# Start-up schedule of the K/V and first Q blocks: weight and h load order, slab splitting between the scalar and vector engines, and K-transpose placement

A Trainium2 kernel in raw Bass, reviewed for correctness before it was run.

## The reference

~~~python
import math
import jax, jax.numpy as jnp
from jax import lax
import numpy as np
D_MODEL = 2048
BATCH = 1
SEQ = 256
DEPTH = 2
CHUNK = 64
N_MIXERS = 2
N_ATTN_LAYERS = (DEPTH + 1) // 2
N_SGU_LAYERS = DEPTH // 2
HEAD_DIM = 64
N_HEADS = D_MODEL // HEAD_DIM
N_KV_HEADS = 4
GROUP = N_HEADS // N_KV_HEADS
Q_WIDTH = N_HEADS * HEAD_DIM
KV_WIDTH = N_KV_HEADS * HEAD_DIM
QKV_WIDTH = Q_WIDTH + 2 * KV_WIDTH
WINDOW = 128
WINDOW_CHUNKS = WINDOW // CHUNK
BAND = WINDOW_CHUNKS * CHUNK
ROT_DIM = HEAD_DIM // 4
ROPE_THETA = 500000.0
NEG_INF = -1e30
SGU_BLOCK = 128
SGU_WIDTH = D_MODEL
SGU_GROUPS = 8
SGU_GROUP_DIM = SGU_WIDTH // SGU_GROUPS
D_FF = 4 * D_MODEL
NORM_EPS = 1e-6
POS_OFFSET_MAX = 65536
kernel_name = "hybrid_swa_sink_gmlp_trunk"
def rms_norm(x, g):
    xf = x.astype(jnp.float32)
    y = xf * lax.rsqrt(jnp.mean(xf * xf, axis=-1, keepdims=True) + NORM_EPS)
    return (y * g.astype(jnp.float32)).astype(x.dtype)
def partial_rotary(t, cos, sin):
    half = ROT_DIM // 2
    tr = t[..., :ROT_DIM].astype(jnp.float32)
    t1, t2 = tr[..., :half], tr[..., half:]
    rot = jnp.concatenate([t1 * cos - t2 * sin, t2 * cos + t1 * sin], axis=-1)
    return jnp.concatenate([rot.astype(t.dtype), t[..., ROT_DIM:]], axis=-1)
def chunk_band(t):
    parts = []
    for s in range(WINDOW_CHUNKS - 1, -1, -1):
        if s == 0:
            parts.append(t)
        else:
            pad = [(0, 0), (s, 0)] + [(0, 0)] * (t.ndim - 2)
            parts.append(jnp.pad(t[:, :-s], pad))
    return jnp.concatenate(parts, axis=2)
def sliding_window_sink_attention(h, positions, w_qkv, w_o, sinks):
    B, S, _ = h.shape
    n_chunks = S // CHUNK
    qkv = h @ w_qkv
    q = qkv[..., :Q_WIDTH].reshape(B, S, N_HEADS, HEAD_DIM)
    k = qkv[..., Q_WIDTH:Q_WIDTH + KV_WIDTH].reshape(B, S, N_KV_HEADS, HEAD_DIM)
    v = qkv[..., Q_WIDTH + KV_WIDTH:].reshape(B, S, N_KV_HEADS, HEAD_DIM)
    inv_freq = ROPE_THETA ** (-jnp.arange(0, ROT_DIM, 2, dtype=jnp.float32) / ROT_DIM)
    ang = positions.astype(jnp.float32)[..., None] * inv_freq
    cos = jnp.cos(ang)[:, :, None, :]
    sin = jnp.sin(ang)[:, :, None, :]
    q = partial_rotary(q, cos, sin)
    k = partial_rotary(k, cos, sin)
    q = q.reshape(B, n_chunks, CHUNK, N_KV_HEADS, GROUP, HEAD_DIM).astype(jnp.float32)
    kb = chunk_band(k.reshape(B, n_chunks, CHUNK, N_KV_HEADS, HEAD_DIM)).astype(jnp.float32)
    vb = chunk_band(v.reshape(B, n_chunks, CHUNK, N_KV_HEADS, HEAD_DIM)).astype(jnp.float32)
    shift_j = (WINDOW_CHUNKS - 1) - jnp.arange(BAND) // CHUNK
    valid = jnp.arange(n_chunks)[:, None] >= shift_j[None, :]
    scale = 1.0 / math.sqrt(HEAD_DIM)
    scores = jnp.einsum('bcqkgd,bcjkd->bckgqj', q, kb) * scale
    scores = jnp.where(valid[None, :, None, None, None, :], scores, NEG_INF)
    sink = sinks.astype(jnp.float32).reshape(1, 1, N_KV_HEADS, GROUP, 1, 1)
    m = jnp.maximum(jnp.max(scores, axis=-1, keepdims=True), sink)
    p = jnp.exp(scores - m)
    probs = p / (jnp.sum(p, axis=-1, keepdims=True) + jnp.exp(sink - m))
    o = jnp.einsum('bckgqj,bcjkd->bcqkgd', probs, vb)
    o = o.reshape(B, S, Q_WIDTH).astype(h.dtype)
    return o @ w_o
def chunked_spatial_gating(h, w_in, ln_g, ln_b, w_s, b_s):
    B, S, _ = h.shape
    z = jax.nn.gelu(h @ w_in)
    u, v = z[..., :SGU_WIDTH], z[..., SGU_WIDTH:]
    vf = v.astype(jnp.float32)
    mu = jnp.mean(vf, axis=-1, keepdims=True)
    var = jnp.mean(jnp.square(vf - mu), axis=-1, keepdims=True)
    vn = (vf - mu) * lax.rsqrt(var + NORM_EPS) * ln_g.astype(jnp.float32) + ln_b.astype(jnp.float32)
    vn = vn.reshape(B, S // SGU_BLOCK, SGU_BLOCK, SGU_GROUPS, SGU_GROUP_DIM)
    cidx = jnp.arange(SGU_BLOCK) // CHUNK
    mask = cidx[None, :] <= cidx[:, None]
    ws = jnp.where(mask[None], w_s.astype(jnp.float32), 0.0)
    sv = jnp.einsum('gij,bnjgc->bnigc', ws, vn) + b_s.astype(jnp.float32).T[:, :, None]
    gated = u.astype(jnp.float32) * sv.reshape(B, S, SGU_WIDTH)
    return gated.astype(h.dtype) @ w_out_placeholder_guard(w_s, gated) if False else None
def w_out_placeholder_guard(a, b):
    return a
def sgu_mixer(h, w_in, ln_g, ln_b, w_s, b_s, w_out):
    B, S, _ = h.shape
    z = jax.nn.gelu(h @ w_in)
    u, v = z[..., :SGU_WIDTH], z[..., SGU_WIDTH:]
    vf = v.astype(jnp.float32)
    mu = jnp.mean(vf, axis=-1, keepdims=True)
    var = jnp.mean(jnp.square(vf - mu), axis=-1, keepdims=True)
    vn = (vf - mu) * lax.rsqrt(var + NORM_EPS) * ln_g.astype(jnp.float32) + ln_b.astype(jnp.float32)
    vn = vn.reshape(B, S // SGU_BLOCK, SGU_BLOCK, SGU_GROUPS, SGU_GROUP_DIM)
    cidx = jnp.arange(SGU_BLOCK) // CHUNK
    mask = cidx[None, :] <= cidx[:, None]
    ws = jnp.where(mask[None], w_s.astype(jnp.float32), 0.0)
    sv = jnp.einsum('gij,bnjgc->bnigc', ws, vn) + b_s.astype(jnp.float32).T[:, :, None]
    gated = u.astype(jnp.float32) * sv.reshape(B, S, SGU_WIDTH)
    return gated.astype(h.dtype) @ w_out
def squared_relu_mlp(h, w_up, w_down):
    return jnp.square(jax.nn.relu(h @ w_up)) @ w_down
def setup_inputs(seed: int = 0) -> dict:
    key = jax.random.key(seed)
    ks = jax.random.split(key, 16)
    f32 = jnp.float32
    x = jax.random.normal(ks[0], (BATCH, SEQ, D_MODEL), f32)
    offsets = jax.random.randint(ks[1], (BATCH, 1), 0, POS_OFFSET_MAX, dtype=jnp.int32)
    positions = offsets + jnp.arange(SEQ, dtype=jnp.int32)[None, :]
    norm_gains = 1.0 + 0.05 * jax.random.normal(ks[2], (DEPTH, 4, D_MODEL), f32)
    attn_w_qkv = jax.random.normal(ks[3], (N_ATTN_LAYERS, D_MODEL, QKV_WIDTH), f32) * D_MODEL ** -0.5
    attn_w_o = jax.random.normal(ks[4], (N_ATTN_LAYERS, Q_WIDTH, D_MODEL), f32) * Q_WIDTH ** -0.5
    attn_sinks = jax.random.normal(ks[5], (N_ATTN_LAYERS, N_HEADS), f32)
    sgu_w_in = jax.random.normal(ks[6], (N_SGU_LAYERS, D_MODEL, 2 * SGU_WIDTH), f32) * D_MODEL ** -0.5
    sgu_ln_g = 1.0 + 0.05 * jax.random.normal(ks[7], (N_SGU_LAYERS, SGU_WIDTH), f32)
    sgu_ln_b = 0.02 * jax.random.normal(ks[8], (N_SGU_LAYERS, SGU_WIDTH), f32)
    sgu_w_s = jax.random.normal(ks[9], (N_SGU_LAYERS, SGU_GROUPS, SGU_BLOCK, SGU_BLOCK), f32) * SGU_BLOCK ** -0.5
    sgu_b_s = 0.1 * jax.random.normal(ks[10], (N_SGU_LAYERS, SGU_GROUPS, SGU_BLOCK), f32)
    sgu_w_out = jax.random.normal(ks[11], (N_SGU_LAYERS, SGU_WIDTH, D_MODEL), f32) * SGU_WIDTH ** -0.5
    mlp_w_up = jax.random.normal(ks[12], (DEPTH, D_MODEL, D_FF), f32) * D_MODEL ** -0.5
    mlp_w_down = jax.random.normal(ks[13], (DEPTH, D_FF, D_MODEL), f32) * D_FF ** -0.5
    return {"x": x, "positions": positions, "norm_gains": norm_gains,
            "attn_w_qkv": attn_w_qkv, "attn_w_o": attn_w_o, "attn_sinks": attn_sinks,
            "sgu_w_in": sgu_w_in, "sgu_ln_g": sgu_ln_g, "sgu_ln_b": sgu_ln_b,
            "sgu_w_s": sgu_w_s, "sgu_b_s": sgu_b_s, "sgu_w_out": sgu_w_out,
            "mlp_w_up": mlp_w_up, "mlp_w_down": mlp_w_down}
def reference(x, positions, norm_gains, attn_w_qkv, attn_w_o, attn_sinks,
              sgu_w_in, sgu_ln_g, sgu_ln_b, sgu_w_s, sgu_b_s, sgu_w_out,
              mlp_w_up, mlp_w_down):
    h = x
    for i in range(DEPTH):
        g = norm_gains[i]
        j = i // N_MIXERS
        a = rms_norm(h, g[0])
        if i % N_MIXERS == 0:
            a = sliding_window_sink_attention(a, positions, attn_w_qkv[j], attn_w_o[j], attn_sinks[j])
        else:
            a = sgu_mixer(a, sgu_w_in[j], sgu_ln_g[j], sgu_ln_b[j], sgu_w_s[j], sgu_b_s[j], sgu_w_out[j])
        h = h + rms_norm(a, g[1])
        c = squared_relu_mlp(rms_norm(h, g[2]), mlp_w_up[i], mlp_w_down[i])
        h = h + rms_norm(c, g[3])
    return h
_drawn_inputs = setup_inputs
def setup_inputs(seed=0):
    import zlib
    import numpy as np
    out = dict(_drawn_inputs(seed))
    spreads = {}
    factors = {'attn_sinks': 6.809, 'sgu_ln_b': 5.769}
    for name, (base, spread) in spreads.items():
        noise = np.random.default_rng([zlib.crc32(name.encode()), seed]).standard_normal(out[name].shape)
        drawn = base * np.exp(spread * noise) if base else spread * noise
        out[name] = __import__('jax').numpy.asarray(drawn.astype(out[name].dtype))
    for name, factor in factors.items():
        out[name] = (out[name] * factor).astype(out[name].dtype)
    return out
~~~

## The kernel before

This version passed the check below.

Parts that the change does not touch are left out, as marked.

~~~python
import math
from contextlib import ExitStack, contextmanager
import numpy as np
import concourse.bass as bass
from concourse import mybir
F32 = mybir.dt.float32
F32R = mybir.dt.float32r
I32 = mybir.dt.int32
ALU = mybir.AluOpType
ACT = mybir.ActivationFunctionType
AX_X = mybir.AxisListType.X
P = 128
SEQ = 256
TOK = SEQ // P
D = 2048
KB = D // P
COL = 512
NB = D // COL
SLAB_KB = 2
SLAB = SLAB_KB * COL
RAW_SLOTS = 4
SLOTS = 8
LEAD = 3
PAIRS = KB // SLAB_KB // 2
QUARTERS = 4
HEADS, HD, KVH = 32, 64, 4
GROUP = HEADS // KVH
PAIRED = GROUP // 2
CHUNK = 64
ROT = HD // 4
HALF = ROT // 2
THETA = 500000.0
SG = 8
SGD = D // SG
EPS = 1e-6
SCALE = 1.0 / math.sqrt(HD)
UNIT = [(0, 0), (1, 0), (2, 0), (0, 1), (1, 1), (2, 1), (3, 0), (3, 1)]
UNITS = len(UNIT)
X_PARTS = [(0,), (1,)] + [(2 * i, 2 * i + 1) for i in range(1, KB // SLAB_KB)]
HALVED = 4
H_PARTS = [(t, part) for part in range(2) for t in range(TOK)]
B_KV, B_Q, B_WO = 0, 1, 5
B_MLP0 = B_WO + NB
B_V = B_MLP0 + 2 * NB * QUARTERS
B_U, B_OUT = B_V + NB, B_V + 2 * NB
B_MLP1 = B_V + 3 * NB
BLOCKS = B_MLP1 + 2 * NB * QUARTERS
T_MLP0 = UNITS
T_V = T_MLP0
T_U = T_V + UNITS
T_MLP1 = T_U + UNITS
TWO_PI = 2 * math.pi
# ... lines 53 to 55 left out
ROUNDER = 1.5 * 2.0 ** 23
PI_MAX = float(np.nextafter(np.float32(math.pi), np.float32(0)))
# ... lines 58 to 71 left out
def trunk(nc, x, x_first_in, x_cols, pos_cols, gains, w_qkv, w_o, sinks, w_in, ln_g, ln_b, w_s_turned, b_s_cols, w_out,
          w_up, w_down, out):
    ctx = ExitStack()
    with ctx:
        def sb(name, shape, dt=F32):
            return ctx.enter_context(nc.sbuf_tensor(name, shape, dt))
        def bank(name):
            return ctx.enter_context(nc.psum_tensor(name, [P, COL], F32))
        def sem(name):
            return ctx.enter_context(nc.semaphore(name))
# ... lines 82 to 140 left out
        scores = ctx.enter_context(nc.psum_tensor("scores", [P, 2, COL], F32))
# ... lines 142 to 144 left out
        junk = ob[1]
        x_landed = [sem(f"x_landed{i}") for i in range(len(X_PARTS))]
        h_landed = [sem(f"h_landed{i}") for i in range(len(H_PARTS))]
        part_landed = [sem(f"part_landed{i}") for i in range(HALVED)]
        x_hi = sem("x_hi")
        x_lo = sem("x_lo")
        part_hi = sem("part_hi")
        part_lo = sem("part_lo")
        pos_landed = sem("pos_landed")
# ... lines 154 to 211 left out
        def product_done(eng, blk, t):
            if t == 0:
                eng.wait_ge(half_done, blk + 1)
            else:
                eng.wait_ge(slab_used, (blk + 1) * (2 * PAIRS))
        def up_index(layer, q, j):
            return (layer * QUARTERS + q) * NB + j
# ... lines 219 to 224 left out
        def slab_ahead(blk, i):
            i = i + 2 * LEAD
            return (blk, i) if i < 2 * PAIRS else (blk + 1, i - 2 * PAIRS)
        @block.sync
        def _(sp):
# ... lines 230 to 235 left out
            def load_half(kb):
                i, k = kb // SLAB_KB, kb % SLAB_KB
                sp.dma_start(w_raw[:, i, k * COL:(k + 1) * COL], w_qkv[0][kb * P:(kb + 1) * P, D:D + COL]
                             ).then_inc(slab_landed[i] if k else part_landed[i], 16)
            def load_h(n):
                t, part = H_PARTS[n]
                f = slice(part * D // 2, (part + 1) * D // 2)
                sp.dma_start(h[:, t, f], x[0].rearrange("(t p) n -> p t n", p=P)[:, t, f]).then_inc(h_landed[n], 16)
            def load_block(blk, w, col, kb0=0, slabs=range(2 * PAIRS)):
                rows = w.rearrange("(k p) n -> p k n", p=P)
                for i in slabs:
                    at_least(sp, lo_made, blk * (2 * PAIRS) + (i + 1 - RAW_SLOTS))
                    src = rows[:, bass.ds(kb0 + i * SLAB_KB, SLAB_KB), bass.ds(col, COL)]
                    sp.dma_start(w_raw[:, i % RAW_SLOTS, :].rearrange("p (k n) -> p k n", k=SLAB_KB), src
                                 ).then_inc(slab_landed[i % RAW_SLOTS], 16)
            def load_mlp(base, layer):
                for q0, q1 in ((0, 1), (1, QUARTERS)):
                    with sp.Fori(q0, q1) as q:
                        with sp.Fori(0, NB) as j:
                            load_block(q * (2 * NB) + j + base, w_up[layer], q * D + j * COL)
                        with sp.Fori(0, NB) as j:
                            load_block(q * (2 * NB) + j + (base + NB), w_down[layer], j * COL, q * KB)
            load_x(0)
            load_x(1)
            for i in range(1, 2 * PAIRS):
                load_x(i + 1)
                if i < HALVED:
                    load_half(2 * i)
                    load_half(2 * i + 1)
                else:
                    load_block(B_KV, w_qkv[0], D, slabs=[i])
            load_block(B_Q, w_qkv[0], 0, slabs=[0])
            load_h(0)
            load_block(B_Q, w_qkv[0], 0, slabs=[1])
            for n in range(1, len(H_PARTS)):
                load_h(n)
            load_block(B_Q, w_qkv[0], 0, slabs=range(2, 2 * PAIRS))
            with sp.Fori(1, NB) as j:
                load_block(j + B_Q, w_qkv[0], j * COL)
            with sp.Fori(0, NB) as j:
                load_block(j + B_WO, w_o[0], j * COL)
            load_mlp(B_MLP0, 0)
            with sp.Fori(0, NB) as j:
                load_block(j + B_V, w_in[0], j * COL + D)
            with sp.Fori(0, NB) as j:
                load_block(j + B_U, w_in[0], j * COL)
            with sp.Fori(0, NB) as j:
                load_block(j + B_OUT, w_out[0], j * COL)
            load_mlp(B_MLP1, 1)
            for n in range(UNITS):
                t, c = n // NB, n % NB
                f = slice(c * COL, (c + 1) * COL)
                sp.wait_ge(out_ready, n + 1)
                sp.dma_start(out[0, t * P:(t + 1) * P, f], h[:, t, f]).then_inc(out_stored, 16)
            sp.wait_ge(out_stored, 16 * UNITS)
        @block.gpsimd
        def _(pool):
            nc.gpsimd.memset(ident[:, :], 0.0).then_inc(consts_made, 1)
            pool.wait_ge(consts_made, 1)
            nc.gpsimd.affine_select(out=ident[:, :], in_=ident[:, :], compare_op=ALU.not_equal, fill=1.0,
                                    base=0, pattern=[[-1, P]], channel_multiplier=1).then_inc(consts_made, 1)
# ... lines 297 to 320 left out
        def _(pe):
            def multiply_slab(blk, act_hi, act_lo, i, t, bank=acc, back=2, parts=range(SLAB_KB)):
                if i == 0 and not (isinstance(blk, int) and blk <= B_Q):
                    pe.wait_ge(acc_free, blk * 2 + (t + 1 - 2 * back))
                if t == 0 and parts[-1] == SLAB_KB - 1:
                    pe.wait_ge(lo_made, blk * (2 * PAIRS) + (i + 1))
                for k in parts:
                    kb = i * SLAB_KB + k
                    tok = slice(t * P, (t + 1) * P)
                    col = slice(k * COL, (k + 1) * COL)
                    w1, w2 = w_hi[:, i % SLOTS, col], w_lo[:, i % SLOTS, col]
                    nc.tensor.matmul(bank[t][:, :], lhsT=act_hi[:, kb, tok], rhs=w1, start=(kb == 0), stop=False)
                    nc.tensor.matmul(bank[t][:, :], lhsT=act_hi[:, kb, tok], rhs=w2, start=False, stop=False)
                    last = nc.tensor.matmul(bank[t][:, :], lhsT=act_lo[:, kb, tok], rhs=w1,
                                            start=False, stop=(kb == KB - 1))
                if t == 1:
                    last.then_inc(slab_used, 1)
                elif i == 2 * PAIRS - 1:
                    last.then_inc(half_done, 1)
            def multiply(blk, x_hi, x_lo, pair, t, between=None, j=0, back=2):
# ... lines 341 to 367 left out
            def kv_block():
                tok = [slice(t * P, (t + 1) * P) for t in range(TOK)]
                for kb in range(KB - SLAB_KB):
                    i, k = kb // SLAB_KB, kb % SLAB_KB
                    halved = i < HALVED and k == 0
                    w1, w2 = (w[:, i, k * COL:(k + 1) * COL] for w in (w_hi, w_lo))
                    pe.wait_ge(x_hi, kb + 1)
                    pe.wait_ge(part_hi if halved else hi_made, i + 1)
                    for t in range(TOK):
                        nc.tensor.matmul(sc[t], lhsT=a_hi[:, kb, tok[t]], rhs=w1, start=(kb == 0), stop=False)
                    pe.wait_ge(x_lo, kb + 1)
                    for t in range(TOK):
                        nc.tensor.matmul(sc[t], lhsT=a_lo[:, kb, tok[t]], rhs=w1, start=False, stop=False)
                    pe.wait_ge(part_lo if halved else lo_made, i + 1)
                    for t in range(TOK):
                        last = nc.tensor.matmul(sc[t], lhsT=a_hi[:, kb, tok[t]], rhs=w2, start=False, stop=False)
                    if k == 1:
                        last.then_inc(slab_used, 1)
                pe.wait_ge(x_lo, KB)
                for t in range(TOK):
                    multiply_slab(B_KV, a_hi, a_lo, 2 * PAIRS - 1, t, sc)
            def first_block(blk, use0):
                order = [(t, i) for t in range(TOK) for i in range(6)] + [(t, i) for t in range(TOK) for i in (6, 7)]
                units = {0: 2, 2: 3, 4: 4, 6: 5, 8: 6, 10: 7}
                for step, (t, i) in enumerate(order):
                    pe.wait_ge(t_lo, (use0 + UNIT.index((i // 2, t))) * 4 + (i % 2 + 1) * SLAB_KB)
                    multiply_slab(blk, a_hi, a_lo, i, t)
                    if step in units:
                        transpose_unit(units[step], use0)
                h_base[0] += UNITS
            h_base = [0]
            def plain_block(blk, x_hi, x_lo, hooks=None, between=None, j=0, back=2):
                for pair in range(PAIRS):
                    for half in range(TOK):
                        multiply(blk, x_hi, x_lo, pair, half, (between or {}).get((pair, half)), j, back)
                        for step in (hooks or {}).get((pair, half), ()):
                            step()
            def first_down(blk, index):
                for pair in range(PAIRS):
                    pe.wait_ge(b_ready, index(pair + 1))
                    for half in range(TOK):
# ... lines 409 to 459 left out
            def attend(blk, g, x_hi, x_lo, in_o=False):
                transpose_q(g, 0)
                steps = {
                    (0, 0): [lambda: transpose_q(g, 1), lambda: score(g, 0)],
                    (1, 0): [lambda: score(g, 1)],
                    (2, 1): [lambda: transpose_p(g, 1)],
                    (3, 0): [lambda: weigh_both(g)],
                }
                between = {}
                if in_o:
                    steps[1, 1] = [lambda: transpose_p(g, 0)]
                    steps[2, 0] = [lambda: weigh_v(g, 0)]
                    steps[2, 1] += [lambda: pe.wait_ge(o_lo, 2 * KVH - 1)]
                    between[3, 0] = lambda: weigh_v(g, 1)
                    steps[3, 0] = [lambda: pe.wait_ge(o_lo, 2 * KVH)]
                plain_block(blk, x_hi, x_lo, steps, between, back=1)
            def mlp(base, layer, use0, then):
                def quarter(q, blk, first, then=None, last=False):
                    if isinstance(q, int):
                        if first:
                            first_block(blk, use0)
                        else:
                            plain_block(blk, a_hi, a_lo)
                        for j in range(1, NB):
                            plain_block(blk + j, a_hi, a_lo, j=j)
                    else:
                        with pe.Fori(0, NB // 2) as j:
                            for odd in range(2):
                                plain_block(j * 2 + (blk + odd), a_hi, a_lo, j=odd)
                    first_down(blk + NB, lambda j: b_index(layer, q, j))
                    for j in range(1, NB - 1 if last else NB):
                        plain_block(blk + (NB + j), b_hi, b_lo, j=j)
                    if last:
                        last_block(blk + 2 * NB - 1, then)
                quarter(0, base, True)
                with pe.Fori(1, QUARTERS - 1) as q:
                    quarter(q, q * (2 * NB) + base, False)
                quarter(QUARTERS - 1, base + (QUARTERS - 1) * 2 * NB, False, then, True)
            pe.wait_ge(zeros_made, 1)
            idle_products(8)
            kv_block()
            def transpose_k(t):
                pe.wait_ge(consts_made, 2)
                pe.wait_ge(rotated, 1)
                for g in range(KVH):
                    last = nc.tensor.transpose(tb[t][:, g * P:(g + 1) * P], k_sb[:, t, g * P:(g + 1) * P],
                                               ident[:, :])
                last.then_inc(kt_filled, 1)
            plain_block(B_Q, a_hi, a_lo, {(1, 1): [lambda: transpose_k(0)], (2, 0): [lambda: transpose_k(1)]})
            pe.wait_ge(kt_copied, 2)
            with pe.Fori(0, KVH - 1) as g:
                attend(g + (B_Q + 1), g, a_hi, a_lo)
            pe.wait_ge(o_lo, 2 * (KVH - 1))
            attend(B_WO, KVH - 1, b_hi, b_lo, in_o=True)
            for j in range(1, NB - 1):
                plain_block(j + B_WO, b_hi, b_lo, j=j)
            last_block(B_WO + NB - 1, 0)
            mlp(B_MLP0, 0, 0, T_V)
            first_block(B_V, T_V)
            for j in range(1, NB):
                plain_block(j + B_V, a_hi, a_lo, j=j)
            def gate(c):
                for t in range(TOK):
                    pe.wait_ge(normed, 2 * c + t + 1)
                    at_least(pe, gates_ready, 2 * (c - 1) + t + 1)
                    for i in range(2):
                        g = 2 * c + i
                        last = nc.tensor.matmul(ob[t][:, i * SGD:(i + 1) * SGD], lhsT=wsT[:, g, :],
                                                rhs=y[:, t, g * SGD:(g + 1) * SGD], start=True, stop=True)
                    last.then_inc(gates_made, 1)
            def first_gates():
                pe.wait_ge(ws_landed, 32)
                pe.wait_ge(ws_masked, 1)
                gate(0)
            plain_block(B_U, a_hi, a_lo, {
                (1, 0): [first_gates], (2, 0): [lambda: gate(1)],
                (3, 0): [lambda: gate(2)], (3, 1): [lambda: gate(3)]})
            for j in range(1, NB):
                plain_block(j + B_U, a_hi, a_lo, j=j)
            first_down(B_OUT, u_index)
            for j in range(1, NB - 1):
                plain_block(j + B_OUT, b_hi, b_lo, j=j)
            last_block(B_OUT + NB - 1, T_MLP1 - UNITS)
            mlp(B_MLP1, 1, T_MLP1 - UNITS, None)
        @block.scalar
        def _(act):
            def split_slab(blk, i):
                act.wait_ge(slab_landed[i % RAW_SLOTS],
                            blk * (32 * PAIRS // RAW_SLOTS) + 16 * (i // RAW_SLOTS + 1))
                at_least(act, slab_used, blk * (2 * PAIRS) + (i + 1 - SLOTS))
                nc.scalar.activation(w_hi[:, i % SLOTS, :], w_raw[:, i % RAW_SLOTS, :], ACT.Copy).then_inc(hi_made, 1)
            def split_slabs(blk, pair):
                for i in (2 * pair, 2 * pair + 1):
                    split_slab(blk, i)
            def split_next(blk, *slabs):
                for i in slabs:
                    if not (isinstance(blk, int) and blk == BLOCKS - 1 and i + 2 * LEAD >= 2 * PAIRS):
                        split_slab(*slab_ahead(blk, i))
            def split_ahead(blk, pair):
                split_next(blk, 2 * pair, 2 * pair + 1)
            def split_unit(n, use0, norm):
                pair, t = UNIT[n]
                act.wait_ge(t_filled, use0 + n + 1)
                for k in range(4):
                    kb = 4 * pair + k
                    last = nc.scalar.activation(a_hi[:, kb, t * P:(t + 1) * P], tb[n % 2][:, k * P:(k + 1) * P],
                                                ACT.Copy, scale=gain_cols[:, norm * KB + kb:norm * KB + kb + 1])
                last.then_inc(t_hi, 1)
# ... lines 568 to 580 left out
            norms = [0]
            def square_h(t, part):
                f = slice(part * D // 2, (part + 1) * D // 2)
                nc.scalar.activation(b_hi[:, 8 * part + 4 * t:8 * part + 4 * t + 4, :].rearrange("p k n -> p (k n)"),
                                     h[:, t, f], ACT.Square, accum_out=pre_ssq[:, part, t:t + 1]).then_inc(norm_sum, 1)
            def kv_block(evac):
                def raw_x(kb):
                    return x_first[:, 0:SEQ] if kb == 0 else xT[:, kb, :]
                def gained(kb):
                    nc.scalar.activation(a_hi[:, kb, :], raw_x(kb), ACT.Copy, scale=gain_cols[:, kb:kb + 1]
                                         ).then_inc(x_hi, 1)
                def split_half(kb):
                    i, k = kb // SLAB_KB, kb % SLAB_KB
                    col = slice(k * COL, (k + 1) * COL)
                    act.wait_ge(slab_landed[i] if k else part_landed[i], 16)
                    nc.scalar.activation(w_hi[:, i, col], w_raw[:, i, col], ACT.Copy
                                         ).then_inc(hi_made if k else part_hi, 1)
                def square_x(n):
                    act.wait_ge(h_landed[n], 16)
                    square_h(*H_PARTS[n])
                for n, kbs in enumerate(X_PARTS):
                    act.wait_ge(x_landed[n], 16)
                    for kb in kbs:
                        gained(kb)
                        if kb // SLAB_KB < HALVED:
                            split_half(kb)
                    if kbs[0] // SLAB_KB >= HALVED:
                        split_slab(B_KV, kbs[0] // SLAB_KB)
                act.dma_start(pos_i[:, :], pos_cols).then_inc(pos_landed, 16)
                act.dma_start(sink_rows[:, :], sinks[0].partition_broadcast(P)).then_inc(sinks_landed, 16)
                split_next(B_KV, 2)
                square_x(0)
                split_next(B_KV, 3)
                for n in range(1, len(H_PARTS)):
                    square_x(n)
                take_root()
                split_next(B_KV, 4)
                act.wait_ge(norm_done, norms[0])
                evac(0)
                evac(1)
                split_next(B_KV, 5, 6)
            def first_block(blk, use0, norm, evac):
                h0 = h_seen[0]
                h_seen[0] += UNITS
                def square(t, part):
                    act.wait_ge(h_ready, h0 + UNIT.index((2 * part + 1, t)) + 1)
                    square_h(t, part)
                split_unit(2, use0, norm)
                split_ahead(blk - 1, 3)
                split_unit(3, use0, norm)
                split_unit(4, use0, norm)
                split_next(blk, 0)
                square(0, 0)
                split_unit(5, use0, norm)
                split_next(blk, 1)
                square(1, 0)
                split_unit(6, use0, norm)
                split_next(blk, 2)
                square(0, 1)
                split_unit(7, use0, norm)
                square(1, 1)
                take_root()
                split_next(blk, 3)
                act.wait_ge(norm_done, norms[0])
                evac(0)
# ... lines 646 to 658 left out
            def product_to_y(base, j, n=None):
                for pair in range(PAIRS):
                    split_ahead(base + j, pair)
                if n is not None:
                    for t in range(TOK):
                        square_y(base + j, j, t, n)
            def last_block(blk, n, then=None):
                for pair in range(PAIRS - 1):
                    split_ahead(blk, pair)
                square_y(blk, NB - 1, 0, n)
# ... lines 669 to 674 left out
            def mlp(base, layer, use0, n, then):
# ... lines 676 to 684 left out
                def quarter(q, blk, first, last):
                    if first:
                        first_block(blk, use0, 4 * layer + 2, lambda t: up_tile(blk, t, 0, s_first))
                        for pair in range(PAIRS):
                            split_ahead(blk + 1, pair)
                        up_evac(blk + 1, 1)
                        s_to_b(q, 0)
                    else:
                        for pair in range(PAIRS):
                            split_ahead(blk, pair)
                        up_evac(blk, 0)
# ... lines 696 to 720 left out
                quarter(QUARTERS - 1, base + (QUARTERS - 1) * 2 * NB, False, True)
            for k in range(SLAB_KB):
                act.dma_start(w_raw[:, 0, k * COL:(k + 1) * COL], w_qkv[0][k * P:(k + 1) * P, D:D + COL]
                              ).then_inc(slab_landed[0] if k else part_landed[0], 16)
            act.wait_ge(consts_made, 2)
            nc.scalar.activation(warm[:, :], ident[:, 0:1], ACT.Sqrt)
            def kv_evac(t):
                product_done(act, B_KV, t)
                once = sc[t][:, 0:256].rearrange("p (g d) -> p g d", g=KVH)
                nc.scalar.activation(k_sb[:, t, :].rearrange("p (g e d) -> p g e d", g=KVH, e=2),
# ... lines 731 to 736 left out
            nc.scalar.activation(sincos[:, :, :, :], red[:, :, :, :], ACT.Sin).then_inc(sincos_made, 1)
            split_next(B_KV, 7)
            def q_evac(blk, t):
                read_out(blk, t, s[:, t, :], ACT.Copy).then_inc(acc_free, 1)
            split_ahead(B_Q, 0)
            split_ahead(B_Q, 1)
            for t in range(TOK):
                act.wait_ge(kt_filled, t + 1)
# ... lines 745 to 807 left out
            with act.Fori(0, KVH - 1) as g:
                attend(g + (B_Q + 1), g, True)
            attend(B_WO, KVH - 1, False)
            for t in range(TOK):
# ... lines 812 to 819 left out
            def v_evac(j):
                for t in range(TOK):
                    v_tile(j, t)
            first_block(B_V, T_V, 4, lambda t: v_tile(0, t))
            for j in range(1, NB):
                for pair in range(PAIRS):
                    split_ahead(j + B_V, pair)
                v_evac(j)
# ... lines 828 to 831 left out
            take_root()
            for pair in range(1, PAIRS):
                split_ahead(B_U, pair)
            u_evac(0)
# ... lines 836 to 855 left out
        def _(dve):
# ... lines 857 to 859 left out
            def split_slab(blk, i):
                dve.wait_ge(hi_made, blk * (2 * PAIRS) + (i + 1))
                nc.vector.tensor_tensor(w_lo[:, i % SLOTS, :], w_raw[:, i % RAW_SLOTS, :],
                                        w_hi[:, i % SLOTS, :].bitcast(F32), ALU.subtract).then_inc(lo_made, 1)
            def split_slabs(blk, pair):
                for i in (2 * pair, 2 * pair + 1):
                    split_slab(blk, i)
            def split_next(blk, *slabs):
                for i in slabs:
                    if not (isinstance(blk, int) and blk == BLOCKS - 1 and i + 2 * LEAD >= 2 * PAIRS):
                        split_slab(*slab_ahead(blk, i))
            def split_ahead(blk, pair):
                split_next(blk, 2 * pair, 2 * pair + 1)
            def split_unit(n, use0, norm):
                pair, t = UNIT[n]
                dve.wait_ge(t_hi, use0 + n + 1)
                for k in range(4):
                    kb = 4 * pair + k
                    tok = slice(t * P, (t + 1) * P)
                    nc.vector.scalar_tensor_tensor(
                        out=a_lo[:, kb, tok], in0=tb[n % 2][:, k * P:(k + 1) * P],
                        scalar=gain_cols[:, norm * KB + kb:norm * KB + kb + 1],
                        in1=a_hi[:, kb, tok].bitcast(F32), op0=ALU.mult, op1=ALU.subtract).then_inc(t_lo, 1)
            def turn_s(dst, values):
                for src in range(4):
# ... lines 885 to 889 left out
            def turn(blk, values=s):
                dve.wait_ge(lo_made, blk * (2 * PAIRS) + 4)
                for slab in range(4):
                    last = turn_s(slab, values)
# ... lines 894 to 906 left out
                last = pair == NB - 1
                nc.vector.scalar_tensor_tensor(out=h[:, t, f], in0=s[:, t, :] if last else y[:, t, f],
                                               scalar=r_out[:, t:t + 1],
                                               in1=h[:, t, f], op0=ALU.mult, op1=ALU.add).then_inc(done, 1)
            def mean(tok=slice(0, TOK)):
                norms[0] += 1
                nc.vector.tensor_scalar(mean_sq[:, tok], sum_sq[:, tok], 1.0 / D, EPS, ALU.mult, ALU.add
                                        ).then_inc(norm_mean, 1)
            def inverse(dst, tok=slice(0, TOK)):
                dve.wait_ge(norm_root, norms[0])
                nc.vector.reciprocal(dst[:, tok], root[:, tok]).then_inc(norm_done, 1)
            def kv_block():
                def low_of_x(kb):
                    dve.wait_ge(x_hi, kb + 1)
                    nc.vector.scalar_tensor_tensor(
                        out=a_lo[:, kb, :], in0=x_first[:, 0:SEQ] if kb == 0 else xT[:, kb, :],
                        scalar=gain_cols[:, kb:kb + 1],
                        in1=a_hi[:, kb, :].bitcast(F32), op0=ALU.mult, op1=ALU.subtract).then_inc(x_lo, 1)
                def split_half(kb):
                    i, k = kb // SLAB_KB, kb % SLAB_KB
                    col = slice(k * COL, (k + 1) * COL)
                    dve.wait_ge(hi_made if k else part_hi, i + 1)
                    nc.vector.tensor_tensor(w_lo[:, i, col], w_raw[:, i, col], w_hi[:, i, col].bitcast(F32),
                                            ALU.subtract).then_inc(lo_made if k else part_lo, 1)
                for kbs in X_PARTS:
                    for kb in kbs:
                        low_of_x(kb)
                        if kb // SLAB_KB < HALVED:
                            split_half(kb)
                    if kbs[0] // SLAB_KB >= HALVED:
                        split_slab(B_KV, kbs[0] // SLAB_KB)
                split_next(B_KV, 2, 3)
                rotary_angles()
                sums[0] += 2 * TOK
                dve.wait_ge(norm_sum, sums[0])
                link(nc.vector.tensor_tensor(sum_sq[:, :], pre_ssq[:, 0, :], pre_ssq[:, 1, :], ALU.add))
                mean()
                inverse(r_in)
                split_next(B_KV, 4, 5, 6)
            def first_block(blk, use0, norm):
                split_unit(2, use0, norm)
                split_ahead(blk - 1, 3)
                update_h(4)
                split_unit(3, use0, norm)
                update_h(5)
                split_unit(4, use0, norm)
                update_h(6)
                split_next(blk, 0)
                split_unit(5, use0, norm)
                split_next(blk, 1)
                update_h(7)
                split_unit(6, use0, norm)
                split_next(blk, 2)
                split_unit(7, use0, norm)
                sums[0] += 2 * TOK
                dve.wait_ge(norm_sum, sums[0])
                link(nc.vector.tensor_tensor(sum_sq[:, :], pre_ssq[:, 0, :], pre_ssq[:, 1, :], ALU.add))
                mean()
                inverse(r_in)
                split_next(blk, 3)
                split_ahead(blk, 2)
                split_ahead(blk, 3)
            def tile_to_y(blk, j, add, t):
# ... lines 970 to 987 left out
            def product_to_y(blk0, j, add, n=None):
                for pair in range(PAIRS):
                    split_ahead(blk0 + j, pair)
                to_y(blk0 + j, j, add)
# ... lines 992 to 994 left out
            def finish_y(blk0, add, n, then=None):
                for j in range(1, NB - 1):
                    product_to_y(blk0, j, add, n)
                blk = blk0 + NB - 1
                for pair in range(PAIRS - 1):
                    split_ahead(blk, pair)
                dve.wait_ge(y_squared, n + 2 * (NB - 1))
# ... lines 1002 to 1023 left out
            def mlp(base, layer, use0, n, then):
# ... lines 1025 to 1027 left out
                def quarter(q, blk, first, last):
# ... lines 1029 to 1036 left out
                    else:
                        for pair in range(PAIRS):
                            split_ahead(blk, pair)
                    with dve.Fori(2 if first else 1, NB) as j:
# ... lines 1041 to 1079 left out
                                        ).then_inc(angles_made, 1)
            nc.vector.memset(b_hi[:, 0:2, :].bitcast(F32), 0.0).then_inc(zeros_made, 1)
            kv_block()
            def rotate(x, tiles, heads):
                t1, t2 = x[:, :, :, 0:HALF], x[:, :, :, HALF:ROT]
                n = tiles.stop - tiles.start
                sin, cos = (sincos[:, i, tiles].unsqueeze(2).to_broadcast([P, n, heads, HALF]) for i in range(2))
                part = [rot[:, i, tiles, 0:heads, :] for i in range(4)]
                nc.vector.tensor_tensor(part[0], t1, cos, ALU.mult)
                nc.vector.tensor_tensor(part[1], t2, sin, ALU.mult)
                nc.vector.tensor_tensor(part[2], t2, cos, ALU.mult)
                link(nc.vector.tensor_tensor(part[3], t1, sin, ALU.mult))
                nc.vector.tensor_tensor(t1, part[0], part[1], ALU.subtract)
                nc.vector.tensor_tensor(t2, part[2], part[3], ALU.add).then_inc(rotated, 1)
            dve.wait_ge(sincos_made, 1)
            dve.wait_ge(qkv_evac, 2)
            rotate(k_sb.rearrange("p t (h d) -> p t h d", h=GROUP), slice(0, TOK), GROUP)
            split_next(B_KV, 7)
            split_ahead(B_Q, 0)
            dve.wait_ge(acc_free, 2 * B_KV + 2)
            nc.vector.tensor_copy(v_band[0:CHUNK, 1, :], v_band[CHUNK:P, 0, :])
            link(nc.vector.tensor_copy(v_band[CHUNK:P, 1, :], v_band[0:CHUNK, 2, :]))
            split_ahead(B_Q, 1)
            split_ahead(B_Q, 2)
            split_next(B_Q, 6)
            def rotate_q(blk, t):
                dve.wait_ge(acc_free, blk * 2 + (t + 1))
                rotate(s[:, t:t + 1, :].rearrange("p t (h d) -> p t h d", h=GROUP), slice(t, t + 1), GROUP)
            rotate_q(B_Q, 0)
            rotate_q(B_Q, 1)
            split_next(B_Q, 7)
            dve.wait_ge(sinks_landed, 16)
            for i in range(2):
                half = slice(i * CHUNK, (i + 1) * CHUNK)
                last = nc.vector.tensor_scalar(
                    neg_sink[half, :, :, :],
                    sink_rows[half, :].rearrange("p (g a i e) -> p i g e a", g=KVH, a=2, i=2)[:, i], -1.0, None, ALU.mult)
            link(last)
            def copy_cur(g):
                if isinstance(g, int):
                    k_now, v_now = kT[:, g, :], v_band[:, :, g * HD:(g + 1) * HD]
                else:
                    k_now = kT[:, bass.ds(g, 1), :].rearrange("p g n -> p (g n)")
                    v_now = v_band[:, :, bass.ds(g * HD, HD)]
                nc.vector.tensor_copy(k_cur, k_now)
                nc.vector.tensor_copy(v_cur, v_now).then_inc(cur_copied, 1)
            def copy_qT(g):
                dve.wait_ge(qt_filled, g * 2 + 2)
                nc.vector.tensor_copy(qT[:, 2:4, :, :].rearrange("p c h n -> p h c n"),
                                      tb[1][:, :].rearrange("p (h c n) -> p h c n", h=PAIRED, c=2)
                                      ).then_inc(qt_copied_dve, 1)
            def row_max(g, half):
                sink = neg_sink[:, bass.ds(g, 1), :, :].rearrange("p g e a -> p g (e a)").to_broadcast([P, 2, PAIRED])
                dve.wait_ge(scores_made, g * 2 + (half + 1))
# ... lines 1134 to 1171 left out
            LINKS = 2 * 4 + TOK
# ... lines 1173 to 1200 left out
            with chain.loop(0, KVH - 1, LINKS) as g:
                attend(g + (B_Q + 1), g, True)
            attend(B_WO, KVH - 1, False)
            to_y(B_WO, 0, False)
# ... lines 1205 to 1217 left out
            with chain.loop(1, NB - 1, TOK) as j:
                for pair in range(PAIRS):
                    split_ahead(j + B_V, pair)
                v_stats(j)
            for pair in range(PAIRS):
                split_ahead(NB - 1 + B_V, pair)
            v_stats(NB - 1)
# ... lines 1225 to 1282 left out
def kernel(**inputs):
# ... lines 1284 to 1306 left out
    for name, value in sent.items():
        a = np.ascontiguousarray(value)
        arrays[f"in_{name}"] = a
        args.append(nc.dram_tensor(f"in_{name}", a.shape, mybir.dt.from_np(a.dtype), kind="ExternalInput").ap())
    out = nc.dram_tensor("out_0", arrays["in_x"].shape, F32, kind="ExternalOutput").ap()
# ... lines 1312 to 1315 left out
~~~

## The change

The change shortens the opening of the trunk, where the tensor engine waits for its first operands. The vector engine, idle at that point, takes over rounding the first half slab of K/V weights from the scalar engine. Loads and splits of the first Q block's slabs are interleaved with the h loads and their squares, and more Q slabs are split before the norm statistics are needed. The K transposes and one Q-block split move slightly later, so neither engine stalls on a value that is not ready yet.

~~~diff
--- before.py
+++ after.py
@@ -264,13 +264,12 @@
                     load_half(2 * i + 1)
                 else:
                     load_block(B_KV, w_qkv[0], D, slabs=[i])
             load_block(B_Q, w_qkv[0], 0, slabs=[0])
-            load_h(0)
-            load_block(B_Q, w_qkv[0], 0, slabs=[1])
-            for n in range(1, len(H_PARTS)):
+            for n in range(len(H_PARTS)):
+                load_block(B_Q, w_qkv[0], 0, slabs=[n + 1])
                 load_h(n)
-            load_block(B_Q, w_qkv[0], 0, slabs=range(2, 2 * PAIRS))
+            load_block(B_Q, w_qkv[0], 0, slabs=range(len(H_PARTS) + 1, 2 * PAIRS))
             with sp.Fori(1, NB) as j:
                 load_block(j + B_Q, w_qkv[0], j * COL)
             with sp.Fori(0, NB) as j:
                 load_block(j + B_WO, w_o[0], j * COL)
@@ -504,9 +503,9 @@
                 for g in range(KVH):
                     last = nc.tensor.transpose(tb[t][:, g * P:(g + 1) * P], k_sb[:, t, g * P:(g + 1) * P],
                                                ident[:, :])
                 last.then_inc(kt_filled, 1)
-            plain_block(B_Q, a_hi, a_lo, {(1, 1): [lambda: transpose_k(0)], (2, 0): [lambda: transpose_k(1)]})
+            plain_block(B_Q, a_hi, a_lo, {(2, 0): [lambda: transpose_k(0)], (2, 1): [lambda: transpose_k(1)]})
             pe.wait_ge(kt_copied, 2)
             with pe.Fori(0, KVH - 1) as g:
                 attend(g + (B_Q + 1), g, a_hi, a_lo)
             pe.wait_ge(o_lo, 2 * (KVH - 1))
@@ -601,25 +600,22 @@
                 for n, kbs in enumerate(X_PARTS):
                     act.wait_ge(x_landed[n], 16)
                     for kb in kbs:
                         gained(kb)
-                        if kb // SLAB_KB < HALVED:
+                        if 0 < kb < HALVED * SLAB_KB:
                             split_half(kb)
                     if kbs[0] // SLAB_KB >= HALVED:
                         split_slab(B_KV, kbs[0] // SLAB_KB)
                 act.dma_start(pos_i[:, :], pos_cols).then_inc(pos_landed, 16)
                 act.dma_start(sink_rows[:, :], sinks[0].partition_broadcast(P)).then_inc(sinks_landed, 16)
                 split_next(B_KV, 2)
-                square_x(0)
-                split_next(B_KV, 3)
-                for n in range(1, len(H_PARTS)):
+                for n in range(len(H_PARTS)):
+                    split_next(B_KV, 3 + n)
                     square_x(n)
                 take_root()
-                split_next(B_KV, 4)
                 act.wait_ge(norm_done, norms[0])
                 evac(0)
                 evac(1)
-                split_next(B_KV, 5, 6)
             def first_block(blk, use0, norm, evac):
                 h0 = h_seen[0]
                 h_seen[0] += UNITS
                 def square(t, part):
@@ -927,23 +923,25 @@
                     col = slice(k * COL, (k + 1) * COL)
                     dve.wait_ge(hi_made if k else part_hi, i + 1)
                     nc.vector.tensor_tensor(w_lo[:, i, col], w_raw[:, i, col], w_hi[:, i, col].bitcast(F32),
                                             ALU.subtract).then_inc(lo_made if k else part_lo, 1)
+                dve.wait_ge(part_landed[0], 16)
+                nc.vector.tensor_copy(w_hi[:, 0, 0:COL], w_raw[:, 0, 0:COL]).then_inc(part_hi, 1)
                 for kbs in X_PARTS:
                     for kb in kbs:
                         low_of_x(kb)
                         if kb // SLAB_KB < HALVED:
                             split_half(kb)
                     if kbs[0] // SLAB_KB >= HALVED:
                         split_slab(B_KV, kbs[0] // SLAB_KB)
-                split_next(B_KV, 2, 3)
+                split_next(B_KV, 2, 3, 4)
                 rotary_angles()
+                split_next(B_KV, 5, 6)
                 sums[0] += 2 * TOK
                 dve.wait_ge(norm_sum, sums[0])
                 link(nc.vector.tensor_tensor(sum_sq[:, :], pre_ssq[:, 0, :], pre_ssq[:, 1, :], ALU.add))
                 mean()
                 inverse(r_in)
-                split_next(B_KV, 4, 5, 6)
             def first_block(blk, use0, norm):
                 split_unit(2, use0, norm)
                 split_ahead(blk - 1, 3)
                 update_h(4)
@@ -1100,13 +1098,13 @@
             nc.vector.tensor_copy(v_band[0:CHUNK, 1, :], v_band[CHUNK:P, 0, :])
             link(nc.vector.tensor_copy(v_band[CHUNK:P, 1, :], v_band[0:CHUNK, 2, :]))
             split_ahead(B_Q, 1)
             split_ahead(B_Q, 2)
-            split_next(B_Q, 6)
             def rotate_q(blk, t):
                 dve.wait_ge(acc_free, blk * 2 + (t + 1))
                 rotate(s[:, t:t + 1, :].rearrange("p t (h d) -> p t h d", h=GROUP), slice(t, t + 1), GROUP)
             rotate_q(B_Q, 0)
+            split_next(B_Q, 6)
             rotate_q(B_Q, 1)
             split_next(B_Q, 7)
             dve.wait_ge(sinks_landed, 16)
             for i in range(2):
~~~

## The check

The check is the build for the chip, then a run in the instruction-level simulator with its race detector on. The run must end, and the outputs must be finite and agree with the reference within bounds. The ways it can end:

A. it passes
B. a data race: two accesses to the same memory (SBUF, PSUM or DRAM) that nothing orders, a PSUM bank conflict among them
C. a semaphore race: a wait that different increments can meet, or an increment or clear that is not ordered with a wait and can change what the wait sees
D. deadlock or hang: instructions wait on each other for ever, whether the build finds the cycle, the simulator stops, or the run times out
E. NaN or inf turns up in an output or on the way
F. wrong values: finite, but they differ from the reference by more than the check allows
G. a read of memory that was never written or still holds another tile's data, or an access out of bounds
H. the build refuses the kernel: no space, an operand or instruction that the hardware rules do not allow, or a check of the builder such as low-precision accumulation
I. the chip stops the program with an error

## The review, before the run

**`part_hi` (least trusted).** Before, all four increments came from ACT in `split_half` with `k == 0` (kb = 0, 2, 4, 6), so value i+1 meant half slab i. Now DVE makes one, `nc.vector.tensor_copy(w_hi[:, 0, 0:COL], ...).then_inc(part_hi, 1)`. ACT makes three, because `if 0 < kb < HALVED * SLAB_KB` skips only kb 0. The total is still 4.

What orders DVE's increment before ACT's first one at kb = 2?
- On the way there ACT waits for `x_landed[0..2]`, `slab_landed[0] >= 16` and `part_landed[1] >= 16`. All are DMA completions.
- SP issues `load_half(2)` with no wait on DVE. SP's first tie to DVE is the load of K/V slab 4, on `lo_made >= 1`.
- No listed wait puts ACT's increments for i = 1, 2, 3 behind DVE's copy.

PE's first trip of `kv_block` waits for `x_hi >= 1`, an ACT increment, and then `part_hi >= 1`. It then reads `w_hi[:, 0, 0:COL]` in two matmuls. Either DVE's copy or ACT's kb = 2 split can raise `part_hi` to 1. In the second case PE reads a half slab that nobody has written.

PE's waits on `x_lo` and `part_lo`, which would tie it to DVE, come after those matmuls. DVE's own `wait_ge(part_hi, 1)` in `split_half(0)` is equally ambiguous, although DVE issued the copy itself. On the clock DVE should be first, since ACT has other work before kb = 2. That is timing, not order, and a race detector should object. A separate semaphore for the copy would remove the doubt.

**Q slab loads.** `load_block(B_Q, ...)` slab i waits for `lo_made >= 5 + i`. Slab 3 needs 8, which is all of K/V. Slab 4 needs 9, which is DVE's split of Q slab 0. DVE gets that from `hi_made >= 9`, ACT's first split after K/V. Each `load_h(n)` follows slab n+1, matching ACT's `split_next(B_KV, 3 + n)` before `square_x(n)`. There is no cycle.

**Split counts.** `slab_ahead(B_KV, i)` gives Q slab i-2. ACT splits Q slabs 0 to 4 before the evacuation. DVE splits 0, 1, 2, then runs `rotary_angles`, then 3 and 4. Both orders are ascending with five each, as before. `split_next(B_KV, 7)` still follows.

**Norm handshake.** DVE now needs `hi_made >= 13` before its `norm_sum` wait. ACT makes the 13th before `square_x(3)`, and none of that needs `norm_mean`. `take_root` comes after all four squares. Safe.

**Slot reuse.** ACT's Q slab 4 needs `slab_used >= 5`, which PE reaches from K/V data alone. Raw slots are guarded by `lo_made`. DVE's copy reads raw slot 0 after `part_landed[0] >= 16`. SP's overwrite of it waits for a later DVE split.

**K transposes.** At (2, 0) PE has consumed Q slabs 4 and 5, whose low parts need `lo_made` 13 and 14. DVE makes the 14th after rotating K, before anything that needs `kt_filled`. Slabs 6 and 7 are split by ACT in `split_ahead(B_Q, 0)`, ahead of its `kt_filled` waits. No deadlock.

**`split_next(B_Q, 6)` after `rotate_q(B_Q, 0)`.** This is block 2 slab 4. `acc_free >= 3` needs PE's first Q half and ACT's evacuation. Loading that slab needs `lo_made >= 17`, already made. The rotary scratch differs per tile. Safe.

**b_hi as square scratch.** The first square follows splits needing `slab_used >= 1` and `>= 2`, so PE's idle products are over.

**Dtype and numerics.** DVE already writes the low operands the matmuls consume, so rounding into `w_hi` on DVE looks legal. `w_lo` is formed from the stored `w_hi`, so a slightly different rounding is compensated.

Chances: A 0.15, B 0.07, C 0.71, D 0.02, E 0.01, F 0.01, G 0.01, H 0.02, I 0.00.

Forecast: C

## The result

The version failed with a semaphore race.

~~~text
SemaphoreRace: Activation (I-8787) increments semaphore 119:part_hi from 1 to 2 and is not ordered after DVE (I-11694)'s wait for it >= 1, which can be met by DVE (I-11690) (incremented it to 1) and also by this update: on hardware the wait may pass after either.
~~~

## The repair

A later version passed the same check. Against the failing version:

~~~diff
--- before.py
+++ after.py
@@ -142,18 +142,19 @@
         sc = [scores[:, 0, :], scores[:, 1, :]]
         ob = [bank("o0"), bank("o1")]
         sums_of = [acc, sc]
         junk = ob[1]
         x_landed = [sem(f"x_landed{i}") for i in range(len(X_PARTS))]
         h_landed = [sem(f"h_landed{i}") for i in range(len(H_PARTS))]
         part_landed = [sem(f"part_landed{i}") for i in range(HALVED)]
         x_hi = sem("x_hi")
         x_lo = sem("x_lo")
+        first_hi = sem("first_hi")
         part_hi = sem("part_hi")
         part_lo = sem("part_lo")
         pos_landed = sem("pos_landed")
         sinks_landed = sem("sinks_landed")
         ws_landed = sem("ws_landed")
         bs_landed = sem("bs_landed")
         row_landed = [sem(f"row_landed{i}") for i in range(6)]
         slab_landed = [sem(f"slab_landed{i}") for i in range(RAW_SLOTS)]
         out_stored = sem("out_stored")
@@ -365,19 +366,24 @@
                 for _ in range(count):
                     nc.tensor.matmul(ob[1][:, :], lhsT=zeros[:, 0:P], rhs=zeros, start=True, stop=True)
             def kv_block():
                 tok = [slice(t * P, (t + 1) * P) for t in range(TOK)]
                 for kb in range(KB - SLAB_KB):
                     i, k = kb // SLAB_KB, kb % SLAB_KB
                     halved = i < HALVED and k == 0
                     w1, w2 = (w[:, i, k * COL:(k + 1) * COL] for w in (w_hi, w_lo))
                     pe.wait_ge(x_hi, kb + 1)
-                    pe.wait_ge(part_hi if halved else hi_made, i + 1)
+                    if kb == 0:
+                        pe.wait_ge(first_hi, 1)
+                    elif halved:
+                        pe.wait_ge(part_hi, i)
+                    else:
+                        pe.wait_ge(hi_made, i + 1)
                     for t in range(TOK):
                         nc.tensor.matmul(sc[t], lhsT=a_hi[:, kb, tok[t]], rhs=w1, start=(kb == 0), stop=False)
                     pe.wait_ge(x_lo, kb + 1)
                     for t in range(TOK):
                         nc.tensor.matmul(sc[t], lhsT=a_lo[:, kb, tok[t]], rhs=w1, start=False, stop=False)
                     pe.wait_ge(part_lo if halved else lo_made, i + 1)
                     for t in range(TOK):
                         last = nc.tensor.matmul(sc[t], lhsT=a_hi[:, kb, tok[t]], rhs=w2, start=False, stop=False)
                     if k == 1:
@@ -915,23 +921,28 @@
                 def low_of_x(kb):
                     dve.wait_ge(x_hi, kb + 1)
                     nc.vector.scalar_tensor_tensor(
                         out=a_lo[:, kb, :], in0=x_first[:, 0:SEQ] if kb == 0 else xT[:, kb, :],
                         scalar=gain_cols[:, kb:kb + 1],
                         in1=a_hi[:, kb, :].bitcast(F32), op0=ALU.mult, op1=ALU.subtract).then_inc(x_lo, 1)
                 def split_half(kb):
                     i, k = kb // SLAB_KB, kb % SLAB_KB
                     col = slice(k * COL, (k + 1) * COL)
-                    dve.wait_ge(hi_made if k else part_hi, i + 1)
+                    if kb == 0:
+                        dve.wait_ge(first_hi, 1)
+                    elif k == 0:
+                        dve.wait_ge(part_hi, i)
+                    else:
+                        dve.wait_ge(hi_made, i + 1)
                     nc.vector.tensor_tensor(w_lo[:, i, col], w_raw[:, i, col], w_hi[:, i, col].bitcast(F32),
                                             ALU.subtract).then_inc(lo_made if k else part_lo, 1)
                 dve.wait_ge(part_landed[0], 16)
-                nc.vector.tensor_copy(w_hi[:, 0, 0:COL], w_raw[:, 0, 0:COL]).then_inc(part_hi, 1)
+                nc.vector.tensor_copy(w_hi[:, 0, 0:COL], w_raw[:, 0, 0:COL]).then_inc(first_hi, 1)
                 for kbs in X_PARTS:
                     for kb in kbs:
                         low_of_x(kb)
                         if kb // SLAB_KB < HALVED:
                             split_half(kb)
                     if kbs[0] // SLAB_KB >= HALVED:
                         split_slab(B_KV, kbs[0] // SLAB_KB)
                 split_next(B_KV, 2, 3, 4)
                 rotary_angles()
~~~

## Which parts matter

Each of these was run through the same check:

- only the part of the repair at lines 151 to 151 (from `part_hi = sem("part_hi")`) of the failing version: failed with a semaphore race, as before
- the repair without its part at lines 374 to 374 (from `pe.wait_ge(part_hi if halved else hi_made, i + 1)`) of the failing version: failed with a data race ("RaceCondition: Single-core race (core 0) / READ(w_hi) without proper synchronization with prior op WRITE(w_hi) which is DVE instruction #2, but this READ is only synchronized with DVE instructions through #1. / Prior Instruction I-11690 : DVE TensorCopy wait:S[part_landed0]>=16 out=[dt.float32r@w_hi_set:[[8192, 128], [1, 512]]] in=[dt.float32@w_raw_set:[[4096, 128], [1, 512]]]  update:S[first_hi]++1")
- the repair without its part at lines 924 to 924 (from `dve.wait_ge(hi_made if k else part_hi, i + 1)`) of the failing version: failed with a data race ("RaceCondition: Single-core race (core 0) / READ(w_hi) without proper synchronization with prior op WRITE(w_hi) which is DVE instruction #2, but this READ is only synchronized with DVE instructions through #0. / Prior Instruction I-11690 : DVE TensorCopy wait:S[part_landed0]>=16 out=[dt.float32r@w_hi_set:[[8192, 128], [1, 512]]] in=[dt.float32@w_raw_set:[[4096, 128], [1, 512]]]  update:S[first_hi]++1")
- the repair without its part at lines 928 to 928 (from `nc.vector.tensor_copy(w_hi[:, 0, 0:COL], w_raw[:, 0, 0:COL]).then_inc(`) of the failing version: deadlocked ("DeadlockException: Deadlock detected! / simulate(): machine quiescent with 39 timeline(s) still parked — deadlock: /   core 0 I-11694: parked on SemWait { wait: SyncWait { sync_type: semaphore, id: 119, ant_name: Some("first_hi"), wait_mode: sem_ge_imm, wait_value: Some(1), wait_reg: None }, receive_overhead_ns: 7 }")

## Why

**The fault.** In the version that passed, all four increments of `part_hi` came from ACT in program order, at kb = 0, 2, 4 and 6. The value i+1 therefore meant that half slab i was written.

The change moved the first of these to DVE: `nc.vector.tensor_copy(w_hi[:, 0, 0:COL], w_raw[:, 0, 0:COL]).then_inc(part_hi, 1)`. ACT kept the other three through `if 0 < kb < HALVED * SLAB_KB:`. The waits did not change. The value 1 could now mean "DVE copied half slab 0" or "ACT split half slab 1".

**How the message arises.** I-11690 is the DVE TensorCopy, as the later data-race runs name it. I-11694 waits on DVE for `part_hi >= 1`. The only DVE wait on `part_hi` with that value is in `split_half(0)`, where i+1 = 1.

The update from 1 to 2 follows DVE's single increment, so it is ACT's first, at kb = 2. On its way there the printed code has ACT wait for `consts_made`, which GPSIMD raises, and for `x_landed[0..2]`, `slab_landed[0]` and `part_landed[1]`, which are DMA completions. It no longer waits for `part_landed[0]`, which DVE's copy needs. No wait shown puts ACT's update after DVE's wait, so either update may satisfy that wait.

In the simulated run DVE's increment came first ("incremented it to 1"). The report is about an order that nothing guarantees.

PE's first trip has the same ambiguity: `pe.wait_ge(part_hi if halved else hi_made, i + 1)` with i = 0. The tool stopped at DVE's wait, so the failing run itself does not show PE's.

**The repair.** `first_hi` carries only DVE's copy. PE and DVE wait for `first_hi >= 1` at kb = 0. `part_hi` carries only ACT's three increments, and the waits become `part_hi >= i` for i = 1, 2, 3. Each value again has one meaning.

The declaration is not enough alone, and each of the other three parts is needed:
- The declaration alone changes nothing: the same semaphore race.
- Without the PE part, PE's first wait is met by ACT's kb = 2 split, and the tool reports a `w_hi` read not ordered after I-11690. PE's wait at i = 3 would also ask for 4 of 3 increments, but the race is reported first.
- Without the DVE wait part, the tool reports the same kind of unordered read, with DVE instructions synchronised only "through #0".
- Without the increment part, the run deadlocks. The copy stands before DVE's kb = 0 wait in DVE's stream and still increments `part_hi`, so nothing ever increments `first_hi`. The parked I-11694 waits for `first_hi >= 1`.

The two data-race runs show a cure, not a silenced check. When the kb = 0 wait rests on ACT's increment, the copy is unordered with the read of its output.

The repair does not touch the new order of loads, slab splits, squares and K transposes, or the moved `split_next(B_Q, 6)`. They pass with it and have no part in the fault.

**Not settled.** No run shows wrong values from the failing version, or whether the checker would also have flagged PE's wait there. The data-race messages do not name the reading engine. That it is PE in one run and DVE in the other is inferred from which wait was left unrepaired.

## On a chip

It could do harm: PE's wait could pass on ACT's kb = 2 increment and two matmuls would read a half of `w_hi` that DVE had not written, because engines synchronise only through semaphores (the Trainium skill, "Trainium Architecture — The Big Picture"). That needs the first five activations of ACT's `kv_block` to finish before DVE's copy; nothing shown measures how likely this is. DVE's own wait is less dangerous, since `low_of_x(0)` stands between the copy and the read, and the skill's "VectorE: DVE Perf Modes" measured that one intervening DVE op removed the stale read.

## The review in hindsight

The review was right. The deciding step was to ask "What orders DVE's increment before ACT's first one at kb = 2?" and then to list the waits ACT passes in `kv_block` on the way there, finding only DMA completions. It left out ACT's earlier wait on `consts_made`, which GPSIMD raises and which, in the code printed, does not tie ACT to DVE. It kept timing apart from order: "On the clock DVE should be first" agrees with the tool's "incremented it to 1".

It argued mainly from PE's wait, while the tool named DVE's. It had covered that one too: "DVE's own `wait_ge(part_hi, 1)` in `split_half(0)` is equally ambiguous, although DVE issued the copy itself." Its proposed remedy, a separate semaphore for the copy, is the one in the repair. The moved loads, splits and transposes that it judged safe are unchanged in the version that passed.

## What to carry to other kernels

When one increment of a counting semaphore moves to another engine, the total may stay right while a value loses its meaning. For each wait, ask whether a different set of increments could reach that value, and close the question with a wait that orders the engines, not with expected timing. If there is none, give the moved producer its own semaphore, move every wait for its value there, and renumber the waits left on the old one. Here leaving out either changed wait gave a data race, and leaving out the increment gave a deadlock.
